# A change to a kernel

A Trainium2 kernel in Tile. Each change is traced through the code before it is run; then its result is given, and at the end why.

## The inputs

From the reference program:

~~~python
D_MODEL = 1024
BATCH = 1
SEQ = 256
DEPTH = 2
POOL_WINDOWS = (2, 4, 8, 16)
POOL_GROUP = 64
POOL_WIDTH = POOL_GROUP * len(POOL_WINDOWS)
ATTN_HEADS = 4
ATTN_HEAD_DIM = 64
ATTN_WIDTH = ATTN_HEADS * ATTN_HEAD_DIM
IDX_HEADS = 8
IDX_DIM = 64
TOPK_MAX = 256
Q_BLOCK = 128
HGRN_HEADS = 4
HGRN_EXPAND = 128
HGRN_HEAD_V = 128
HGRN_KW = HGRN_HEADS * HGRN_EXPAND
HGRN_VW = HGRN_HEADS * HGRN_HEAD_V
HGRN_CHUNK = 64
KEY_MAX = 1.0 - 1e-6
REL_BUCKETS = 32
REL_MAX_DIST = 128
D_FF = 2816
N_SUB = 3
DN_ALPHA = (2 * DEPTH) ** 0.25
DN_BETA = (8 * DEPTH) ** -0.25
LN_EPS = 1e-5
RMS_EPS = 1e-6
MIX_WIDTH = POOL_WIDTH + ATTN_WIDTH + HGRN_VW
MIX_IN_WIDTHS = (POOL_WIDTH, ATTN_WIDTH, ATTN_WIDTH, ATTN_WIDTH, IDX_HEADS * IDX_DIM, IDX_DIM, IDX_HEADS,
                 HGRN_KW, HGRN_KW, HGRN_VW, HGRN_VW, 3 * D_MODEL)
MIX_IN_WIDTH = sum(MIX_IN_WIDTHS)
MIX_SPLITS = tuple(int(s) for s in np.cumsum(MIX_IN_WIDTHS)[:-1])
GRID_W = 64
CTX_LEN = 256
N_ODD = DEPTH // 2
def setup_inputs(seed=0):
    out = dict(first_inputs(seed))
    for name, value in second_inputs(seed + 1).items():
        if name != "x":
            out[name + "_2"] = value
    return out
def setup_inputs(seed=0):
    import zlib
    import numpy as np
    out = dict(_drawn_inputs(seed))
    spreads = {}
    factors = {'b_ada': 4.404,
     'pool_scale': 8.0,
     'hgrn_lb': 8.0,
     'hgrn_norm_g': 8.0,
     'norm_ffn_g_2': 3.151,
     'ffn_conv_b_2': 7.749,
     'gla_ab_2': 8.0,
     'ml_conv_b_2': 8.0,
     'gla_norm_g_2': 7.296,
     'ml_norm_g_2': 4.635,
     'ssd_conv_b_2': 7.152,
     'ssd_d_2': 8.0,
     'ssd_norm_g_2': 3.626}
    for name, (base, spread) in spreads.items():
        noise = np.random.default_rng([zlib.crc32(name.encode()), seed]).standard_normal(out[name].shape)
        drawn = base * np.exp(spread * noise) if base else spread * noise
        out[name] = jnp.asarray(drawn.astype(out[name].dtype))
    for name, factor in factors.items():
        out[name] = (out[name] * factor).astype(out[name].dtype)
    return out
~~~

## The kernel

This version passes the check below. Parts that the changes do not touch are left out, as marked.

~~~python
import math
from contextlib import ExitStack
from itertools import chain, cycle, islice
import numpy as np
import concourse.bass as bass
import concourse.tile as tile
from concourse import mybir
from concourse._compat import with_exitstack
F32 = mybir.dt.float32
F32R = mybir.dt.float32r
U8 = mybir.dt.uint8
AF = mybir.ActivationFunctionType
OP = mybir.AluOpType
AX = mybir.AxisListType
T = 256
D = 1024
KT = 8
DFF = 2816
FT = DFF // 128
ALPHA = 4.0 ** 0.25
LEVELS = (2, 4, 8, 16, 32, 64, 128)
NEG = -3.0e38
# ... lines 23 to 29 stand in the diff
EVEN_OFF = dict(gq=0, gk=256, gv=512, gg=1024, mq=1536, mk=2048, mv=2560, mo=3072, mg=3584)
MIX_OFF = dict(a=0, q=256, k=512, v=768, qi=1024, ki=1536, wi=1600, hq=1608, hf=2120, hi=2632, hg=3144, gates=3656)
def _consts():
    u = np.arange(128)[:, None]
    t = np.arange(128)[None, :]
    f = lambda m: m.astype(np.float32)
    parts = dict(
        ident=f(u == t), flip=f(u + t == 127), off4=0.25 * f(u != t),
# ... lines 38 to 46 left out
        same = (u // L) == (t // L)
# ... lines 48 to 55 left out
    offs = {k: i * 128 for i, k in enumerate(parts)}
    both = dict(ones=np.ones((128, 128), np.float32), cf=f(u <= t), sf=f(u > t), cb=f(u >= t), sb=f(u < t))
    lev = np.concatenate(levf + levb + list(both.values()), axis=1)
    boffs = {k: 1792 + i * 128 for i, k in enumerate(both)}
# ... lines 60 to 76 left out
_COLV = (
    ("c", 8), ("c_2", 8), ("c_ctx_2", 8), ("b_ada", 144), ("ln_g", 48), ("ln_b", 48), ("mod_b_2", 96),
    ("norm_mix_g_2", 16), ("pool_scale", 4), ("ml_conv_b_2", 8), ("ffn_conv_w_2", 792), ("norm_ffn_g_2", 16), ("hgrn_norm_g", 8), ("gla_norm_g_2", 4),
# ... lines 80 to 82 left out
_COLO = {}
# ... lines 84 to 95 left out
class _K:
    def __init__(self, ctx, tc, I, out, dbg=None):
        self.ctx, self.tc, self.nc, self.I, self.out, self.dbg = ctx, tc, tc.nc, I, out, dbg or {}
        en = ctx.enter_context
        self.cp = en(tc.tile_pool(name="consts", bufs=1))
        self.wraw = en(tc.tile_pool(name="wraw", bufs=3))
        self.wsp = en(tc.tile_pool(name="wsplit", bufs=3))
        self.st = en(tc.tile_pool(name="stream", bufs=1))
        self.pp = en(tc.tile_pool(name="psum", bufs=2, space=bass.MemoryType.PSUM))
        self.dram = en(tc.tile_pool(name="scratch", bufs=1, space=bass.MemoryType.DRAM))
        self.gp = None
# ... lines 107 to 112 stand in the diff
            self.nc.gpsimd.dma_start(self.dbg[name], ap)
    def fill(self, units):
        self.credit += units
# ... lines 116 to 121 stand in the diff
    def weave(self, *gens):
        gens = [[g, n, 0] for g, n in gens]
        while gens:
            x = min(gens, key=lambda x: (x[2] + 0.5) / x[1])
            x[2] += 1
            try:
                next(x[0])
# ... lines 129 to 132 left out
    def mm(self, out, lhsT, rhs, start=True, stop=True):
        self.nc.tensor.matmul(out, lhsT, rhs, start=start, stop=stop)
    def ps(self, shape, tag="mm"):
        return self.pp.tile(shape, F32, tag=tag, name=tag, bufs=dict(mm=2, acc=3, aux=2, gv=1)[tag])
    def tt(self, out, a, b, op, eng=None):
        (eng or self.nc.vector).tensor_tensor(out=out, in0=a, in1=b, op=op)
    def mul(self, out, a, b, eng=None):
        self.tt(out, a, b, OP.mult, eng)
    def add(self, out, a, b, eng=None):
        self.tt(out, a, b, OP.add, eng)
    def sub(self, out, a, b, eng=None):
        self.tt(out, a, b, OP.subtract, eng)
    def stt(self, out, a, s, b, op0, op1, **kw):
        self.nc.vector.scalar_tensor_tensor(out, a, s, b, op0=op0, op1=op1, **kw)
    def ts(self, out, a, s1, s2=None, op0=OP.mult, op1=OP.bypass, eng=None):
        if s2 is None:
            (eng or self.nc.vector).tensor_scalar(out, a, s1, None, op0=op0)
        else:
            (eng or self.nc.vector).tensor_scalar(out, a, s1, s2, op0=op0, op1=op1)
    def act(self, out, a, f=AF.Copy, **kw):
        self.nc.scalar.activation(out, a, f, **kw)
    def silu2(self, out, p, th):
        self.act(th, p, AF.Tanh, scale=0.5)
        self.stt(out, th, 1.0, p, OP.add, OP.mult)
    def split(self, h, l, src, eng=None):
        self.act(h, src)
        self.sub(l, src, h.bitcast(F32), eng)
    def col(self, name, i, n=1):
        o = _COLO[name] + i
        return self.colv[:, o:o + n]
# ... lines 163 to 170 left out
    def rows(self, pool, src, n, tag, bufs=1):
        self.flush()
        t = pool.tile([128, n], F32, tag=tag, name=tag, bufs=bufs)
        self.nc.sync.dma_start(t, bass.AP(tensor=src.tensor, offset=src.offset, ap=[[0, 128], [1, n]]))
# ... lines 175 to 177 left out
    def setup(self):
        nc, I, cp = self.nc, self.I, self.cp
        self.small = cp.tile([128, _SMALL.shape[1]], F32, name="small")
        self.ones1 = cp.tile([128, 1], F32, name="ones1")
        nc.vector.memset(self.ones1, 1.0)
        self.ident = self.c("ident")
        self.mhalf = cp.tile([128, 8], F32, name="mhalf")
        nc.vector.memset(self.mhalf, -0.5)
        self.colv = cp.tile([128, _NCOL], F32, name="colv")
        self.cond = cp.tile([128, 24], F32, name="cond")
        with self.tc.tile_pool(name="start", bufs=4) as self.sup:
            self.mods = {(l, j): [cp.tile([128, 8], F32, name=f"m{q}{l}{j}") for q in "AB"] for l in range(2) for j in range(3)}
            self.gates = {k: self.dram.tile([1, D], F32, name=f"gate{k[0]}{k[1]}") for k in self.mods}
            loads = self.start_loads()
            next(loads)
            raw = self.sup.tile([128, 1, 128], F32, tag="vraw", name="vraw", bufs=1)
            self.vectors(0, 1, raw, [nc.scalar, nc.sync],
                         lambda: nc.scalar.dma_start(self.small[:, :128], I["c_small"][:, :128]))
# ... lines 196 to 202 stand in the diff
        raw = pool.tile([128, 16, 128], F32, tag="big", name="vraw", bufs=1)
        self.vectors(1, nb, raw, [nc.scalar])
        nc.sync.dma_start(self.small[:, 128:], I["c_small"][:, 128:])
        for n, k in (("hgrn_norm_g", 8), ("gla_norm_g_2", 4)):
            self.ts(self.col(n, 0, k), self.col(n, 0, k), 0.5)
        self.lev = cp.tile([128, _LEV.shape[1]], F32R, name="levr")
        self.mask = cp.tile([128, _MASK.shape[1]], U8, name="mask")
        for dst, src in ((self.lev, I["c_lev"]), (self.mask, I["c_mask"])):
            n = dst.shape[1]
            for o in range(0, n, 1024):
                m = min(1024, n - o)
# ... lines 214 to 228 stand in the diff
            src, o, r = self.I[name], _COLO[name], 0
            while r < size:
                b, q = divmod(o + r, 128)
                n = min(128 - q, size - r)
                m = (size - r) // 128 if n == 128 and b0 <= b else 1
                if b0 <= b < b1:
                    s = bass.AP(tensor=src.tensor, offset=src.offset + r * 128, ap=[[128, n], [128 * 128, m], [1, 128]])
                    engs[0].dma_start(raw[q:q + n, b - b0:b - b0 + m], s)
                    engs = engs[1:] + engs[:1]
                r += n * m
        if loads is not None:
            loads()
        for b in range(b0, b1, 4):
            p = self.ps([128, 512], "aux")
            n = min(512, _NCOL - b * 128, (b1 - b) * 128)
            for o in range(0, n, 128):
# ... lines 245 to 274 stand in the diff
        w = self.I["w_ada"][0]
        for h in range(2):
            for c in (1, 0):
                c0 = c * D + h * 512
                for k0 in range(0, KT, 4):
                    raw = self.sup.tile([128, 4, 512], F32, tag="sraw", name="sraw", bufs=8)
                    self.nc.sync.dma_start(raw, w[k0 * 128:(k0 + 4) * 128, c0:c0 + 512].rearrange("(a p) n -> p a n", p=128))
                    self.start += [(h, c, k0 + i, raw[:, i]) for i in range(4)]
                    yield
        self.x = self.st.tile([128, 2, D], F32, tag="r", name="r", bufs=1)
        self.nc.sync.dma_start(self.x, self.by_t(self.I["x"][0]))
    def start_mod(self, A, B):
        p = self.ps([128, 2, 8], "acc")
        for i, (h, c, k, raw) in enumerate(self.start):
            s = self.cond[:, k:k + 1]
            o = lambda j: p[:, c, h * 4 + j:h * 4 + j + 1]
            if k == 4:
                for j in range(4):
                    self.mm(o(j), raw[:, j * 128:(j + 1) * 128], s, i + j == 4, False)
            elif k == 0:
                acc = self.sup.tile([128, 512], F32, tag="sacc", name="sacc", bufs=4)
                self.act(acc, raw, AF.Copy, scale=s)
            else:
                self.stt(acc, raw, s, acc, OP.mult, OP.add)
            if k == KT - 1:
                for j in range(4):
# ... lines 301 to 325 stand in the diff
            late()
    def load(self, src, shape, prep=None):
        a, n = shape
        raw = self.wraw.tile([128, 2048], F32, tag="raw", name="raw")
        r = raw[:, :a * n].rearrange("p (a n) -> p a n", a=a)
        if prep is not None:
            prep(r)
        else:
            self.nc.sync.dma_start(r, src)
# ... lines 335 to 352 left out
    def kcols(self, w, c0, n):
        return w[:, c0:c0 + n].rearrange("(k p) n -> p k n", p=128)
    def prod_T(self, p, W, hT, ks=range(KT)):
        for k in ks:
            self.mm3(p, (W[0][:, k], W[1][:, k]), (hT.h[:, k], hT.l[:, k]), k == ks[0], k == ks[-1])
    def dense_T(self, hT, w, c0, n, evac, prep=None):
        for b in range(0, n, 256):
            m = min(256, n - b)
            r = self.load(self.kcols(w, c0 + b, m) if prep is None else None, (KT, m), prep)
# ... lines 362 to 368 left out
    def dense_rows(self, hT, w, c0, n, evac, prep=None):
        for b in range(0, n, 256):
            m = min(256, n - b)
            r = self.load(self.kcols(w, c0 + b, m) if prep is None else None, (KT, m), prep)
            ps = [self.ps([128, 256]) for _ in range(2)]
            for k0 in (0, 4):
                W = self.wsplit(r[:, k0:k0 + 4])
                for t in range(2):
                    s = slice(t * 128, t * 128 + 128)
                    for k in range(4):
                        kk = k0 + k
                        self.mm3(ps[t][:, :m], (hT.h[:, kk, s], hT.l[:, kk, s]), (W[0][:, k], W[1][:, k]),
                                 kk == 0, kk == KT - 1)
# ... lines 382 to 390 left out
        acc = {}
# ... lines 392 to 413 left out
        for k0 in range(0, KT, 2):
            p = self.ps([128, 2, T], "aux")
# ... lines 416 to 430 left out
        self.ts(out, var, eps, None, op0=OP.add)
# ... lines 432 to 434 left out
    def ffn(self, hT, w_in, w_out, post, tail, more):
        with self.tc.tile_pool(name="ffn", bufs=1) as fp:
            G = fp.tile([128, FT, T], F32R, name="gh")
            L = fp.tile([128, FT, T], F32R, name="gl")
            for j in range(0, FT, 2):
                rg = self.load(self.kcols(w_in, j * 128, 256), (KT, 256))
                ru = self.load(self.kcols(w_in, DFF + j * 128, 256), (KT, 256))
                more(fp, j)
                for i in range(2):
                    p = self.ps([128, 2, T])
                    m = slice(i * 128, i * 128 + 128)
                    for q, r in enumerate((rg, ru)):
# ... lines 447 to 450 left out
                    self.mul(g, s, p[:, 1])
                    self.split(G[:, j + i], L[:, j + i], g)
                    self.fill(2)
            self.run(self.dense_out(_Pair(G, L), FT, w_out, post()))
            tail(fp)
    def post_ln(self, i, x, Grow):
        r = self.st.tile([128, 2, D], F32, tag="r", name="r", bufs=1)
        stats = self.st.tile([128, 2, 2, 6], F32, tag="stats", name="stats", bufs=2)
        self.nc.sync.dma_start(r, x)
        G = self.rows(self.st, Grow, D, "G")
        for t in range(2):
            self.ts(r[:, t], r[:, t], ALPHA)
        def evac(h, t, acc):
            s = slice(h * 512, h * 512 + 512)
            u = self.tmp([128, 512])
            self.mul(u, acc, G[:, s])
            self.add(r[:, t, s], r[:, t, s], u)
            self.nc.vector.bn_stats(stats[:, t, h, :], r[:, t, s])
        def finish():
            mv = self.st.tile([128, 2, 4], F32, tag="mv", name="mv", bufs=2)
            for t in range(2):
                self.nc.vector.bn_aggr(mv[:, t, 0:2], stats[:, t])
                self.rstd(mv[:, t, 2:3], mv[:, t, 1:2], 1e-5)
                self.stt(mv[:, t, 3:4], mv[:, t, 0:1], -1.0, mv[:, t, 2:3], OP.mult, OP.mult)
                s = slice(0, 512)
                self.act(r[:, t, s], r[:, t, s], AF.Identity, scale=mv[:, t, 2:3], bias=mv[:, t, 3:4])
                s = slice(512, D)
                self.ts(r[:, t, s], r[:, t, s], mv[:, t, 2:3], mv[:, t, 3:4], OP.mult, OP.add)
            xn = self.dram.tile([128, 2, D], F32, name=f"xn{i}")
            def out(eng=self.nc.gpsimd):
                for h in range(2):
                    s = slice(h * 512, h * 512 + 512)
                    gb = self.st.tile([128, 2, 512], F32, tag="G", name="lngb", bufs=1)
                    for j, v in enumerate(("ln_g", "ln_b")):
                        src = self.I[v][i // 3, i % 3, s]
                        self.nc.sync.dma_start(gb[:, j], bass.AP(tensor=src.tensor, offset=src.offset, ap=[[0, 128], [1, 512]]))
                    for t in range(2):
                        self.mul(r[:, t, s], r[:, t, s], gb[:, 0], eng)
                        self.add(r[:, t, s], r[:, t, s], gb[:, 1], eng)
                        if i < 5:
                            self.nc.sync.dma_start(xn[:, t, s], r[:, t, s])
            return r, xn, out
        return evac, finish
    def first_mod(self, l, j):
# ... lines 495 to 508 stand in the diff
            self.operand(0)
            for i in range(n):
# ... lines 511 to 522 stand in the diff
            self.dump(f"x{(i - 1) // 3}{(i - 1) % 3}", x)
        st = {}
# ... lines 525 to 530 stand in the diff
            self.cur = st["f"]()
            if nxt:
                self.operand(i + 1)
            for part in PARKED[i] if i < len(PARKED) else ():
                self.run(self.park(part, pool))
        def more(pool, step):
# ... lines 537 to 552 left out
    def mix_setup(self):
        nc, I = self.nc, self.I
# ... lines 555 to 559 left out
        p = self.ps([128, 512], "aux")
        self.mm(p[:4, :384], oh[:32, 384:388], oh[:32, :384])
        row = self.tmp([128, 512])
        self.act(row[:4, :384], p[:4, :384])
        self.relrow = d = self.dram.tile([4, 384], F32, name="relrow")
        nc.sync.dma_start(d, row[:4, :384])
    def bias_setup(self):
        nc, d = self.nc, self.relrow
        hank = self.st.tile([128, 4, T], F32, tag="G", name="hank", bufs=1)
        nc.sync.dma_start(hank, bass.AP(tensor=d.tensor, offset=d.offset + 1, ap=[[1, 128], [384, 4], [1, T]]))
        for h in range(2):
            p = self.ps([128, 512], "aux")
            self.mm(p, self.c("flip"), hank[:, 2 * h:2 * h + 2].rearrange("p a b -> p (a b)"))
            self.act(self.relb[:, 2 * h:2 * h + 2].rearrange("p a b -> p (a b)"), p)
    def lower_bound(self):
        nc, I = self.nc, self.I
        e = self.st.tile([128, 2, 512], F32, tag="G", name="lbe", bufs=1)
        src = I["hgrn_lb"]
        nc.sync.dma_start(e, bass.AP(tensor=src.tensor, offset=src.offset, ap=[[0, 128], [512, 2], [1, 512]]))
# ... lines 579 to 584 left out
        self.mul(e, e, m[:, None, :].to_broadcast([128, 2, 512]))
        self.add(m, e[:, 0], e[:, 1])
        self.sub(m, m, e[:, 0])
        self.ts(self.omlb, m, -1.0, 1.0, OP.mult, OP.add)
    def mixer(self, l, hT, post, tail, more):
        I = self.I
        w = I["mix_w_in"][l]
        sgd = self.dram.tile([128, 24, T], F32, name=f"sg{l}")
        with self.tc.tile_pool(name="mix", bufs=1) as mp:
            YH = mp.tile([128, KT, T], F32R, name="yh")
            YL = mp.tile([128, KT, T], F32R, name="yl")
            with self.tc.tile_pool(name="mixin", bufs=1) as hp:
# ... lines 597 to 603 left out
            with self.tc.tile_pool(name="merge", bufs=1) as gp:
# ... lines 605 to 619 left out
        I = self.I
# ... lines 621 to 635 left out
                p2 = self.ps([128, T], "aux")
# ... lines 637 to 680 left out
            p = self.ps([128, 2, 2, 2, 64], "acc")
# ... lines 682 to 693 left out
                p = self.ps([128, 2, 128], "acc")
# ... lines 695 to 699 left out
    def hgrn_in(self, l, hT, w, hp):
        nc = self.nc
        key = hp.tile([128, 2, 512], F32, tag="key", name="hkey", bufs=1)
# ... lines 703 to 712 left out
        self.act(v, v, AF.Ln, scale=-1.0, bias=1.0)
# ... lines 714 to 720 left out
            p = self.ps([128, 2, T], "aux")
# ... lines 722 to 739 left out
                    p = self.ps([128, 512], "acc")
# ... lines 741 to 762 left out
            p = self.ps([128, 128], "acc")
            self.mm(p, Z[:, 0, 7], Z[:, 1, 7])
            self.act(S[:, 2], p)
            po = self.ps([128, 2, 128], "acc")
# ... lines 767 to 774 left out
    def head_norm(self, p, mult, eps=1e-6):
# ... lines 776 to 804 left out
        self.run(self.dense_T(hT, w, 0, 72, ev, prep=prep))
        self.run(self.dense_T(hT, w, MIX_OFF["qi"], 512, lambda i, p: self.act(qi[:, i], p)))
        p = self.ps([128, 2, 8], "aux")
# ... lines 808 to 811 left out
    def attention(self, a, hT, w, ap, YH, YL):
# ... lines 813 to 818 left out
        for t in (1, 0):
# ... lines 820 to 825 left out
                    p = self.ps([128, 2, T], "aux")
# ... lines 827 to 845 left out
            self.ts(sc[:, :n], sc[:, :n], LOWEST, None, OP.is_equal)
            self.ts(sc[:, :n], sc[:, :n], 1.0, BIG, OP.subtract, OP.mult)
# ... lines 848 to 850 left out
        yield from self.dense_T(hT, w, MIX_OFF["q"], 512, lambda i, p: self.act(qk[:, i], p))
        yield from self.dense_rows(hT, w, MIX_OFF["v"], 256, lambda b, m, t, p: self.act(v[:, t, b:b + m], p))
        for t in (1, 0):
            n = 128 * (t + 1)
            tok = slice(t * 128, t * 128 + 128)
            sc = scs[t]
            lg = ap.tile([128, 4, T], F32, tag="lg", name="lg", bufs=1)
            for a in range(2):
                p = self.ps([128, 2, T], "aux")
                for j in range(2):
                    self.mm(p[:, j, :n], q[half(a), j, tok], kk[half(a), j, :n])
                self.stt(lg[:, a:4:2, :n], p[:, :, :n], 64 ** -0.5, self.relb[:, a:4:2, T - n:], OP.mult, OP.add)
# ... lines 863 to 865 left out
            for h in range(4):
                self.act(lg[:, h, :n], lg[:, h, :n], AF.Exp, bias=mx[:, 0, h:h + 1], accum_out=mx[:, 1, h:h + 1])
            nc.vector.reciprocal(mx[:, 2], mx[:, 1])
            for h in range(4):
                self.ts(lg[:, h, :n], lg[:, h, :n], mx[:, 2, h:h + 1])
            yield
            yb = self.ps([128, 2, 128], "aux")
            for h in range(4):
                p = self.ps([128, T], "aux")
                pt = ap.tile([128, T], F32, tag="pt", name="pt", bufs=2)
                for s in range(t + 1):
                    nc.tensor.transpose(p[:, s * 128:(s + 1) * 128], lg[:, h, s * 128:(s + 1) * 128], self.ident)
# ... lines 878 to 884 left out
    def pool_mix(self, l, hT, w, ap, YH, YL):
        nc, I = self.nc, self.I
        a = ap.tile([128, 2, T], F32, name="pa")
        yield from self.dense_rows(hT, w, MIX_OFF["a"], 256, lambda b, m, t, p: self.act(a[:, t, b:b + m], p))
# ... lines 889 to 893 left out
        for j in range(2):
# ... lines 895 to 897 left out
            for g in range(2):
                o = slice(g * 64, g * 64 + 64)
                gs = slice((2 * j + g) * 64, (2 * j + g) * 64 + 64)
                self.mm(p[o, 0:128], a[:, 0, gs], band[:, 3 * g])
                self.mm(p[o, 128:T], a[:, 0, gs], band[:, 3 * g + 2], True, False)
                self.mm(p[o, 128:T], a[:, 1, gs], band[:, 3 * g + 1], False, True)
            f = self.tmp([128, T], "g")
            nc.vector.tensor_copy(f, p)
            p2 = self.ps([128, T])
            self.mm(p2, pw[:, j], f)
            f2 = self.tmp([128, T], "silu")
# ... lines 909 to 934 stand in the diff
    def square_sums(self, x):
        ss = self.st.tile([128, 2, 2], F32, tag="rss", name="rss", bufs=4)
        for t in range(2):
            for h in range(2):
                self.square_sum(x[:, t, h * 512:(h + 1) * 512], ss[:, t, h:h + 1])
        return ss
    def rms(self, ss):
# ... lines 942 to 944 left out
        self.ts(v, v, 1.0 / D, None)
        self.rstd(v, v, 1e-6)
        return v
    def rms_rows(self, x, ss, n):
        v = self.rms(ss)
        for t in range(2):
            self.act(n[:, t, :512], x[:, t, :512], AF.Copy, scale=v[:, t:t + 1])
            self.ts(n[:, t, 512:], x[:, t, 512:], v[:, t:t + 1])
    def gated(self, r, G, ss=None):
        def evac(h, t, acc):
            s = slice(h * 512, h * 512 + 512)
            u = self.tmp([128, 512])
            self.mul(u, acc, G[:, s])
# ... lines 958 to 961 left out
    def softlogs(self, zs, spaces):
        for z, a in zip(zs, spaces):
            self.stt(a, z, -1.0, z, OP.mult, OP.min)
        for a in spaces:
            self.act(a, a, AF.Exp)
        for a in spaces:
            self.act(a, a, AF.Ln, bias=1.0)
        for z, a in zip(zs, spaces):
            self.stt(z, z, 0.0, a, OP.min, OP.subtract)
    def conv3(self, p, wname, w0, stride, bname, bi, out, pool):
# ... lines 972 to 974 left out
        self.act(out, p, AF.Identity, scale=self.col(wname, w0 + stride), bias=self.col(bname, bi))
        self.act(u, p)
        self.stt(v(out)[:, :, 1:], v(u)[:, :, :T - 1], self.col(wname, w0), v(out)[:, :, 1:], OP.mult, OP.add)
        self.stt(v(out)[:, :, :T - 1], v(u)[:, :, 1:], self.col(wname, w0 + 2 * stride), v(out)[:, :, :T - 1], OP.mult, OP.add)
        self.silu2(out, out, u)
    def gla_in(self, o, hT, s, gp, ep):
        nc, I = self.nc, self.I
# ... lines 982 to 989 left out
        self.add(one, self.ident[:, 16:17], self.ident[:, 48:49])
        yield from self.dense_T(hT, w, 0, 80, lambda i, p: self.act(r1T[:80], p[:80], AF.Identity, bias=one[:80]), prep=prep)
        o["qT"] = qT = gp.tile([128, 2, T], F32, tag="gq", name="gq", bufs=1)
        o["kT"] = kT = gp.tile([128, 2, T], F32, tag="gk", name="gk", bufs=1)
        vs = self.sp.tile([128, 2, D], F32, tag="big", name="gvsil", bufs=1)
        o["v"], o["sil"] = v, sil = vs[:, :, 0:512], vs[:, :, 512:D]
# ... lines 996 to 1001 left out
        o["gates"] = gates = ep.tile([128, 2, 16], F32, tag="mgates", name="mgates", bufs=2)
        gb = self.rows(gp, I["ml_gate_b_2"][0], 16, "gateb")
        p = self.ps([128, 2, 16], "aux")
# ... lines 1005 to 1017 left out
            p = [self.ps([128, 256], "aux") for _ in range(2)]
# ... lines 1019 to 1033 left out
    def gla(self, o, s, gp, Y):
# ... lines 1035 to 1039 left out
        for j in range(2):
# ... lines 1041 to 1046 left out
            for qc, kc, d in dirs:
                Z = gp.tile([128, 2, 8, 128], F32, tag="gz", name="gz", bufs=1)
                cs = slice(d * 256 + j * 128, d * 256 + j * 128 + 128)
                for t in range(2):
                    late = t == (1 - d)
                    mm2 = lambda p, c, tt, a, b: (self.mm(p, lah[:, tt, cs], c, a, False),
                                                  self.mm(p, lal[:, tt, cs], c, False, b))
                    p = self.ps([128, 512], "acc")
                    mm2(p, self.lev[:, d * 896:d * 896 + 512], t, True, True)
                    self.act(Z[:, t, 0:4].rearrange("p a b -> p (a b)"), p, AF.Exp)
                    p = self.ps([128, 512], "acc")
# ... lines 1058 to 1060 left out
                    p = self.ps([128, 128], "acc")
# ... lines 1062 to 1087 left out
                    p = self.ps([128, 128], "acc")
# ... lines 1089 to 1093 left out
                    p = self.ps([128, 2, 128], "acc")
# ... lines 1095 to 1097 left out
                    p = self.ps([128, 256], "acc")
# ... lines 1099 to 1106 left out
                po = self.ps([128, 2, 128], "acc")
# ... lines 1108 to 1130 left out
        nc, I = self.nc, self.I
# ... lines 1132 to 1148 left out
    def mlstm(self, o, s, ep, Y, big):
        nc = self.nc
        qT, kT, v1, gates = (o[k] for k in ("mq", "mk", "v1", "gates"))
# ... lines 1152 to 1156 left out
        rows = []
        for d in range(2):
            p = self.ps([128, 2, T], "aux")
# ... lines 1160 to 1175 left out
            p = self.ps([128, 2, 3, 4], "aux")
# ... lines 1177 to 1194 left out
        for h in range(4):
# ... lines 1196 to 1203 left out
                p = self.ps([128, 2, 128], "aux")
# ... lines 1205 to 1209 left out
            for d in range(2):
                if s:
                    kw = krw[:, 1].rearrange("p (t c) -> p t c", t=2)
                    for t in range(2):
                        self.act(kw[:, t], kr[:, t], AF.Copy, scale=ecols[:, t, 1, d, h:h + 1])
                    pst = self.ps([128, 130], "aux")
# ... lines 1216 to 1219 left out
                pe = self.ps([128, 3, 128], "aux")
                bc = self.onehot[:, h:h + 1].to_broadcast([4, 128])
                far = slice(b * 128, b * 128 + 128)
                sc = self.wr("sb" if d else "sf")
                for i in range(2):
                    self.mm(pe[:, 0:2], bc, rows[d][:, i], i == 0, False)
                    self.mm(pe[:, 2], bc, rows[d][:, i, far], False, False)
# ... lines 1227 to 1229 left out
                self.act(E[:, 0:2], pe[:, 0:2], AF.Exp, bias=cols[:, a, 0, d, h:h + 1])
                self.act(E[:, 2], pe[:, 2], AF.Exp, bias=cols[:, b, 0, d, h:h + 1])
                self.mul(E[:, 0:2].rearrange("p a b -> p (a b)"), E[:, 0:2].rearrange("p a b -> p (a b)"), pq[:, a])
                self.mul(E[:, 2], E[:, 2], pq[:, b, far])
                pn = self.ps([128, 2, 130], "gv")
# ... lines 1235 to 1239 left out
                else:
                    nc.vector.tensor_copy(nd[:, :, d], pn)
                    pi = self.ps([128, 2, 130], "gv")
                    for t in range(2):
                        self.mm(pi[:, t], qT[:, h, t * 128:(t + 1) * 128], self.ml_state[:, d, h])
                    for t in range(2):
                        self.stt(nd[:, t, d], pi[:, t], ecols[:, t, 1, d, h:h + 1], nd[:, t, d], OP.mult, OP.add)
# ... lines 1247 to 1249 left out
            self.stt(den, dn, -1.0, dn, OP.mult, OP.max)
            self.tt(den, den, ecols[:, :, 0, :, h], OP.max)
            nc.vector.reciprocal(den, den)
            self.mul(nd[:, :, :, 0:128], nd[:, :, :, 0:128], den[:, :, :, None].to_broadcast([128, 2, 2, 128]))
            self.add(nd[:, :, 0, 0:128], nd[:, :, 0, 0:128], nd[:, :, 1, 0:128])
            sg = o["sig"][:, :, h * 128:h * 128 + 128]
            self.stt(sg, sg, 1.0, nd[:, :, 0, 0:128], OP.add, OP.mult)
# ... lines 1257 to 1260 left out
            self.ts(ss, ss, 1.0 / 128, None)
            self.rstd(ss, ss, 4e-6)
            self.mul(sg, sg, ss[:, :, None].to_broadcast([128, 2, 128]))
            for _ in self.rows_to_T(sg, [self.col("ml_norm_g_2", h)], lambda k: Y(4 + h), "aux"):
                pass
            yield
    def load_rows(self, pool):
        self.crows = n = pool.tile([128, 2, D], F32, tag="big", name="nc", bufs=1)
# ... lines 1269 to 1276 stand in the diff
        self.hc_park = self.dram.tile([128, KT, T], F32, name="hcp")
        self.nc.sync.dma_start(self.hc_park, f)
    def load_context(self, pool, hp):
        f = pool.tile([128, KT, T], F32, tag="big", name="hcf", bufs=1)
        self.hc = self.pair(hp, KT, T, "hc")
        self.nc.sync.dma_start(f, self.hc_park)
        for k in range(0, KT, 4):
            self.split(self.hc.h[:, k:k + 4], self.hc.l[:, k:k + 4], f[:, k:k + 4])
    def park(self, i, pool):
        w = self.I["even_w_in_2"][0]
        i, o = divmod(i, 2)
        if i + o == 0:
            self.ml_park = [self.dram.tile([128, 4, T], F32, name=f"ml{q}") for q in "qkv"]
        dst = self.ml_park[i]
        if i < 2:
            def ev(k, p):
# ... lines 1293 to 1295 left out
                if i:
                    self.ts(out, out, 128 ** -0.5 / 4)
                self.nc.sync.dma_start(dst[:, k], out)
            yield from self.dense_T(self.hc, w, EVEN_OFF["mq"] + i * 512 + o * 256, 256, ev)
        else:
# ... lines 1301 to 1304 left out
            yield from self.dense_rows(self.hc, w, EVEN_OFF["mv"] + o * 256, 256, ev)
    def even_latents(self, n):
# ... lines 1307 to 1314 left out
        self.to_T(n, *self.mods2[0, 0, 0], self.hl)
        yield
    def even(self, xc):
        nc, I = self.nc, self.I
        hc, hl = self.hc, self.hl
        with self.tc.tile_pool(name="even", bufs=1) as ep:
# ... lines 1321 to 1324 left out
            nc.vector.tensor_copy(self.onehot, self.ident[0:4, 0:4])
            self.lowest = ep.tile([128, 128], F32R, name="lowest")
            self.ts(self.lowest, self.ident, -BIG)
            c, l = {}, {}
            with self.tc.tile_pool(name="gla", bufs=1) as gp:
                n = gp.tile([128, 2, D], F32, tag="gz", name="nl", bufs=1)
# ... lines 1331 to 1336 left out
                self.run(self.gla_in(l, hl, 0, gp, ep))
# ... lines 1338 to 1357 left out
            with self.tc.tile_pool(name="late", bufs=1) as lp:
# ... lines 1359 to 1377 left out
    def conv_ffn(self, layer, ss, xc=None):
        nc, I = self.nc, self.I
        w = I["ffn_w_up_2"][layer]
        cw = lambda dy, dx, i: self.col("ffn_conv_w_2", layer * 396 + (dy * 3 + dx) * 44 + i)
        ns = 1 if xc is None else 2
        r, hT = self.r, self.hl if ns == 1 else self.hT
        out_ss = self.st.tile([128, 2, 2], F32, tag="rss", name="rss", bufs=4)
        with self.tc.tile_pool(name="cffn", bufs=1) as fp:
# ... lines 1386 to 1446 left out
        nc, I = self.nc, self.I
# ... lines 1448 to 1452 left out
        p = self.ps([128, 4, 64], "aux")
# ... lines 1454 to 1481 left out
            p2 = self.ps([128, 4, 128], "gv")
# ... lines 1483 to 1489 left out
        p = self.ps([128, 4, 128], "gv")
# ... lines 1491 to 1494 left out
    def odd_group(self, o, g, K, gp, Y, big):
# ... lines 1496 to 1523 left out
        for t in range(2):
            tok = slice(t * 128, t * 128 + 128)
            p = self.ps([128, 128], "aux")
# ... lines 1527 to 1535 left out
            for hq in range(2):
                h0 = g * 8 + hq * 4
                pe = self.ps([128, 512], "aux")
# ... lines 1539 to 1553 left out
                for a in range(4):
                    c0 = (hq * 4 + a) * 64
# ... lines 1556 to 1569 left out
            self.ts(ss, ss, 1.0 / 512, None)
            self.rstd(ss, ss, 4e-6)
            self.ts(z[:, t], z[:, t], ss)
            yield
        for _ in self.rows_to_T(z, [self.col("ssd_norm_g_2", g * 4 + k) for k in range(4)], lambda k: Y[:, g * 4 + k], "aux"):
            yield
    def odd(self):
        nc, I = self.nc, self.I
        hT = self.hT
        with self.tc.tile_pool(name="odd", bufs=1) as gp:
# ... lines 1580 to 1584 left out
            for _ in range(3):
                next(first)
# ... lines 1587 to 1591 left out
            next(first)
            K["dsk"] = self.rows(gp, I["ssd_d_2"][0], 32, "dsk")
            K["wendc"], K["wend"], K["ecum"], K["etot"] = wendc, wend, ecum, etot = (
                t_("wendc"), t_("wend"), t_("ecum"), t_("etot"))
            p = self.ps([128, 2, 64], "aux")
            q = [slice(d * 32, d * 32 + 32) for d in range(2)]
# ... lines 1598 to 1601 left out
            self.stt(wendc, wendc, 0.25, dtc, OP.mult, OP.mult)
            p = self.ps([128, 3, 2, 64], "aux")
            for d in range(2):
                for i, c in enumerate((("cf", "sf"), ("cb", "sb"))[d]):
# ... lines 1606 to 1610 left out
            self.stt(wend, wend, 0.25, dt, OP.mult, OP.mult)
            self.run(first)
# ... lines 1613 to 1618 left out
            G = self.rows(self.st, self.gates2[1, 0, 0], D, "G")
# ... lines 1620 to 1623 left out
            self.weave((self.odd_group(o, 3, K, gp, Y, "mm"), 14), (islice(out, 5), 3))
            split(12)
            self.run(out)
        return ss
    def second_block(self):
        xc = self.dram.tile([128, 2, D], F32, name="xc")
        with self.tc.tile_pool(name="second", bufs=1) as self.sp:
            with self.tc.tile_pool(name="evenT", bufs=1) as self.hp:
# ... lines 1632 to 1638 stand in the diff
                self.lo_pool = 5
                ss, css = self.even(xc)
            self.dump("s000", self.r)
            self.dump("s100", xc)
            with self.tc.tile_pool(name="restT", bufs=1) as hp:
                self.hT = self.pair(hp, KT, 2 * T, "hT")
                self.hl, self.hc = self.hT.tokens(slice(0, T)), self.hT.tokens(slice(T, 2 * T))
                self.context(xc, css, self.mods2[0, 1, 1])
                self.layers(xc, ss)
    def layers(self, xc, ss):
# ... lines 1649 to 1660 left out
        for t in range(2):
            for h in range(2):
                s = slice(h * 512, h * 512 + 512)
                self.stt(r[:, t, s], r[:, t, s], v[t], G[:, s], OP.mult, OP.mult)
                self.nc.sync.dma_start(self.by_t(self.out[0])[:, t, s], r[:, t, s])
@with_exitstack
def _body(ctx, tc, I, out, dbg=None):
    k = _K(ctx, tc, I, out, dbg)
    k.gctx = tc.tile_pool(name="gemv", bufs=2, side="right")
    k.gp = k.gctx.__enter__()
# ... lines 1671 to 1673 left out
_INS = (
    "x", "c", "w_ada", "b_ada", "ln_g", "ln_b", "ffn_w_in", "ffn_w_out", "mix_w_in", "pool_w", "pool_scale", "rel_bias",
    "hgrn_lb", "hgrn_norm_g", "w_branch", "w_out", "c_2", "ctx_2", "c_ctx_2", "mod_w_2", "mod_b_2", "norm_mix_g_2",
    "norm_ffn_g_2", "final_norm_g_2", "ffn_w_up_2", "ffn_conv_w_2", "ffn_conv_b_2", "ffn_w_down_2", "even_w_in_2",
# ... lines 1678 to 1681 left out
def kernel(**inputs):
    import concourse.bacc as _bacc
    from concourse.bass_utils import run_bass_kernel_spmd as _run
    nc = _bacc.Bacc("TRN2", target_bir_lowering=False, num_devices=1)
    arrays, I = {}, {}
# ... lines 1687 to 1689 left out
        I[name] = nc.dram_tensor(f"in_{name}_dram", a.shape, mybir.dt.from_np(a.dtype), kind="ExternalInput").ap()
    out = nc.dram_tensor("out_0_dram", (1, T, D), F32, kind="ExternalOutput").ap()
# ... lines 1692 to 1695 left out
~~~

## The check

Each version is built for the chip and then run in the instruction-level simulator with its race detector on. The run must end, and the outputs must be finite and agree with the reference within bounds. A version can fail by a data race, a semaphore race, a deadlock, NaN or inf, wrong values, a read of memory that it has not written, or a refusal by the build. The simulator fills memory that was never written with NaN and refuses most reads of bytes that still belong to an earlier tile. Tile gives a tile its slot at its first write; tiles of one tag take their slots in the order in which the code first writes them, while other ready work may be reordered; a deadlock over slots is found when the kernel is built.

## Change 1, to the kernel above

~~~diff
--- before.py
+++ after.py
@@ -23,7 +23,7 @@
 LOWEST = -3.4e38
 BIG = 1.0e30
 WINDOWS = (2, 4, 8, 16)
-PACE = (6, 6.5, 8, 7, 7.5, 6.5)
+PACE = (4.2, 5.4, 4.2, 4.2, 4, 4.2)
 LO_POOL = (4, 4, 4, 4, 4, 5)
 PARKED = ((), (0,), (1, 2), (3, 4), (5,))
 FIRST_PARKED = [bool(x) for x in PARKED].index(True)
@@ -107,6 +107,7 @@
         self.nsplit = 0.0
         self.lo_pool = 4
         self.filler, self.credit, self.pace = iter(()), 0, 6
+        self.ready = set()
         self.late = None
     def dump(self, name, ap):
         if name in self.dbg:
@@ -116,6 +117,9 @@
         while self.credit >= self.pace:
             self.credit -= self.pace
             next(self.filler, None)
+    def need(self, gen, key):
+        while key not in self.ready:
+            next(gen)
     def run(self, gen):
         for _ in gen:
             pass
@@ -196,7 +200,7 @@
             self.run(loads)
             self.act(self.cond, self.col("c", 0, 24), AF.Silu)
             self.start_mod(*self.mods[0, 0])
-        self.filler = self.all_mods()
+        self.single, self.double = self.single_mods(), self.double_mods()
     def more_setup(self, pool):
         nc, I, cp = self.nc, self.I, self.cp
         nb = -(-_NCOL // 128)
@@ -214,15 +218,12 @@
                 raw = self.gp.tile([128, 1024], F32, tag="graw", name="craw", bufs=3)
                 nc.sync.dma_start(raw[:, :m], src[:, o:o + m])
                 nc.vector.tensor_copy(dst[:, o:o + m], raw[:, :m])
-    def all_mods(self):
-        second = self.second_mods()
+    def single_mods(self):
         for k in self.mods:
-            if k == (1, 0):
-                yield from islice(second, 5)
             if k != (0, 0):
                 yield from self.first_mod(*k)
             yield from self.first_gate(*k)
-        yield from second
+        yield from self.second_single()
     def vectors(self, b0, b1, raw, engs, loads=None):
         nc = self.nc
         for name, size in _COLV:
@@ -245,30 +246,62 @@
                 m = min(128, n - o)
                 nc.tensor.transpose(p[:, o:o + m], raw[:m, b - b0 + o // 128], self.ident[:m, :m])
             nc.vector.tensor_copy(self.colv[:, b * 128:b * 128 + n], p[:, :n])
-    def gemv(self, w, c0, conds):
+    def gemv(self, w, c0, cd):
         self.flush()
-        accs = [self.gp.tile([128, 512], F32, tag=f"acc{i}", name=f"acc{i}", bufs=1) for i in range(len(conds))]
+        acc = self.gp.tile([128, D], F32, tag="acc", name="acc", bufs=1)
+        for k in range(KT):
+            raw = self.gp.tile([128, D], F32, tag="graw", name="graw", bufs=3)
+            self.nc.sync.dma_start(raw, w[k * 128:(k + 1) * 128, c0:c0 + D])
+            s = self.cond[:, cd + k:cd + k + 1]
+            if k == 0:
+                self.act(acc, raw, AF.Copy, scale=s)
+            else:
+                self.stt(acc, raw, s, acc, OP.mult, OP.add)
+            if k == 3:
+                yield
+        return acc
+    def gemv_sum(self, w, c0, cd):
+        acc = yield from self.gemv(w, c0, cd)
+        p = self.ps([128, 8], "gv")
+        for k in range(8):
+            self.mm(p[:, k:k + 1], acc[:, k * 128:(k + 1) * 128], self.ones1)
+        return p
+    def gemv_cols(self, w, c0, cd, bias, out, plus=0.0):
+        p = yield from self.gemv_sum(w, c0, cd)
+        self.stt(out, p, plus, bias, OP.add, OP.add)
+        yield
+    def gemv2(self, w, c0):
+        p = self.ps([2, 512], "gv")
+        cond = self.cond[:, 8:24].rearrange("p (s k) -> p k s", s=2)
         for k0 in range(0, KT, 2):
             raw = self.gp.tile([128, 2, 512], F32, tag="graw", name="graw", bufs=3)
             self.nc.sync.dma_start(raw, w[k0 * 128:(k0 + 2) * 128, c0:c0 + 512].rearrange("(a p) n -> p a n", p=128))
             for a in range(2):
-                k = k0 + a
-                for acc, cd in zip(accs, conds):
-                    s = self.cond[:, cd + k:cd + k + 1]
-                    if k == 0:
-                        self.act(acc, raw[:, a], AF.Copy, scale=s)
-                    else:
-                        self.stt(acc, raw[:, a], s, acc, OP.mult, OP.add)
-        return accs
-    def gemv_cols(self, w, c0, conds, bias, outs, plus=0.0):
+                self.mm(p, cond[:, k0 + a], raw[:, a], k0 + a == 0, k0 + a == KT - 1)
+            if k0 == 2:
+                yield
+        return p
+    def gemv2_cols(self, w, c0, bias, outs, plus):
         for h in range(2):
             s = slice(h * 4, h * 4 + 4)
-            accs = self.gemv(w, c0 + h * 512, conds)
-            p = self.ps([128, 2, 4], "gv")
-            for i, (acc, out) in enumerate(zip(accs, outs)):
-                for k in range(4):
-                    self.mm(p[:, i, k:k + 1], acc[:, k * 128:(k + 1) * 128], self.ones1)
-                self.stt(out[:, s], p[:, i], plus, bias[:, s], OP.add, OP.add)
+            p = yield from self.gemv2(w, c0 + h * 512)
+            row = self.gp.tile([2, 512], F32, tag="grow", name="grow", bufs=1)
+            self.act(row, p)
+            q = self.ps([128, 4, 2], "gv")
+            for k in range(4):
+                self.nc.tensor.transpose(q[:, k], row[:, k * 128:(k + 1) * 128], self.ident[:2, :2])
+            for i, out in enumerate(outs):
+                self.stt(out[:, s], q[:, :, i], plus, bias[:, s], OP.add, OP.add)
+            yield
+    def gemv2_rows(self, w, c0, bias, out):
+        for h in range(2):
+            s = slice(h * 512, h * 512 + 512)
+            row = self.gp.tile([2, 512], F32, tag="grow", name="grow", bufs=1)
+            src = bias[s]
+            self.nc.sync.dma_start(row, bass.AP(tensor=src.tensor, offset=src.offset, ap=[[0, 2], [1, 512]]))
+            p = yield from self.gemv2(w, c0 + h * 512)
+            self.add(row, p, row)
+            self.nc.sync.dma_start(out[:, s], row)
             yield
     def start_loads(self):
         self.start = []
@@ -301,25 +334,18 @@
                     self.mm(o(j), acc[:, j * 128:(j + 1) * 128], self.ones1, False, i == len(self.start) - 1 and j == 3)
         for c, out, plus in ((1, A, 1.0), (0, B, 0.0)):
             self.stt(out, p[:, c], plus, self.col("b_ada", c * 8, 8), OP.add, OP.add)
-    def gemv_rows(self, w, c0, conds, bias, out, scale=1.0, plus=0.0):
-        n = len(conds)
-        for h in range(2):
-            accs = self.gemv(w, c0 + h * 512, conds)
-            p = self.ps([128, 2, 4], "gv")
-            u = self.gp.tile([128, 2, 4], F32, tag="gu", name="gu", bufs=2)
-            for i, acc in enumerate(accs):
-                for k in range(4):
-                    self.mm(p[:, i, k:k + 1], acc[:, k * 128:(k + 1) * 128], self.ones1)
-                self.stt(u[:, i], p[:, i], plus, bias[:, h * 4:h * 4 + 4], OP.add, OP.add)
-            def rest(h=h, u=u):
-                q = self.ps([8, 128], "gv")
-                r = self.gp.tile([8, 128], F32, tag="gr", name="gr", bufs=2)
-                self.nc.tensor.transpose(q[:4 * n], u.rearrange("p i k -> p (i k)")[:, :4 * n], self.ident)
-                self.ts(r[:4 * n], q[:4 * n], scale)
-                for i in range(n):
-                    self.nc.sync.dma_start(out[i, h * 512:h * 512 + 512].rearrange("(k p) -> k p", p=128), r[4 * i:4 * i + 4])
-            self.late = rest
-            yield
+    def gemv_rows(self, w, c0, cd, bias, out, scale=1.0, plus=0.0):
+        p = yield from self.gemv_sum(w, c0, cd)
+        u = self.gp.tile([128, 8], F32, tag="gu", name="gu", bufs=2)
+        self.stt(u, p, plus, bias, OP.add, OP.add)
+        def rest():
+            q = self.ps([8, 128], "gv")
+            r = self.gp.tile([8, 128], F32, tag="gr", name="gr", bufs=1)
+            self.nc.tensor.transpose(q, u, self.ident)
+            self.ts(r, q, scale)
+            self.nc.sync.dma_start(out[0].rearrange("(k p) -> k p", p=128), r)
+        self.late = rest
+        yield
     def flush(self):
         late, self.late = self.late, None
         if late is not None:
@@ -495,14 +521,16 @@
         A, B = self.mods[l, j]
         w, i = self.I["w_ada"][l], l * 3 + j
         for c, out, plus in ((1, A, 1.0), (0, B, 0.0)):
-            yield from self.gemv_cols(w, (j * 3 + c) * D, [0], self.col("b_ada", l * 72 + (j * 3 + c) * 8, 8), [out], plus)
+            yield from self.gemv_cols(w, (j * 3 + c) * D, 0, self.col("b_ada", l * 72 + (j * 3 + c) * 8, 8), out, plus)
         u = self.gp.tile([128, 8], F32, tag="mu", name="mu", bufs=1)
         self.mul(u, A, self.col("ln_b", i * 8 - 8, 8))
         self.add(B, B, u)
         self.mul(A, A, self.col("ln_g", i * 8 - 8, 8))
+        self.ready.add(("mod", l, j))
     def first_gate(self, l, j):
         c = (j * 3 + 2) * D
-        yield from self.gemv_rows(self.I["w_ada"][l], c, [0], self.col("b_ada", l * 72 + (j * 3 + 2) * 8, 8), self.gates[l, j], 0.5, 1.0)
+        yield from self.gemv_rows(self.I["w_ada"][l], c, 0, self.col("b_ada", l * 72 + (j * 3 + 2) * 8, 8), self.gates[l, j], 0.5, 1.0)
+        self.ready.add(("gate", l, j))
     def first_block(self, n):
         self.cur = (self.x, self.by_t(self.I["x"][0]), None)
         with self.tc.tile_pool(name="first", bufs=1) as self.fbp:
@@ -511,12 +539,14 @@
                 self.sub_block(i, self.hT, i + 1 < n)
     def operand(self, i, hT=None):
         self.hT = self.pair(self.fbp, KT, T, "hT") if hT is None else hT
+        if i:
+            self.need(self.single, ("mod", *divmod(i, 3)))
         self.to_T(self.cur[0], *self.mods[divmod(i, 3)], self.hT)
     def sub_block(self, i, hT, nxt, before=None):
         I = self.I
         l, j = divmod(i, 3)
         self.lo_pool = LO_POOL[i]
-        self.pace = PACE[i]
+        self.pace, self.filler = PACE[i], self.double if j == 1 else self.single
         n, x, out = self.cur
         if i:
             out()
@@ -525,6 +555,7 @@
         def post():
             if before is not None:
                 before()
+            self.need(self.single, ("gate", l, j))
             evac, st["f"] = self.post_ln(i, x, self.gates[l, j][0])
             return evac
         def tail(pool):
@@ -909,26 +940,37 @@
             self.ts(f2, p2, self.col("pool_scale", l * 2 + j))
             self.split(YH[:, j], YL[:, j], f2)
             yield
-    def second_mods(self):
-        I = self.I
+    def double_mods(self):
         self.mods2, self.gates2 = {}, {}
-        for layer in range(2):
-            w = I["mod_w_2"][layer]
-            for j, (c, g) in enumerate(((0, "norm_mix_g_2"), (3, "norm_ffn_g_2"))):
-                ns = 1 if layer and j else 2
-                M = self.cp.tile([128, 2, 2, 8], F32, name=f"mod2{layer}{j}")
-                for q, cc, plus in ((0, c + 1, 1.0), (1, c, 0.0)):
-                    yield from self.gemv_cols(w, cc * D, [8, 16][:ns], self.col("mod_b_2", layer * 48 + cc * 8, 8),
-                                              [M[:, s, q] for s in range(ns)], plus)
-                for s in range(ns):
-                    self.mul(M[:, s, 0], M[:, s, 0], self.col(g, layer * 8, 8))
-                    self.mods2[layer, j, s] = (M[:, s, 0], M[:, s, 1])
-                cc = c + 2
-                ns = 1 if layer else 2
-                rows = self.dram.tile([ns, D], F32, name=f"gates2{layer}{j}")
-                for s in range(ns):
+        for layer, j in ((0, 0), (0, 1), (1, 0)):
+            w, b = self.I["mod_w_2"][layer], self.I["mod_b_2"][layer]
+            M = self.cp.tile([128, 2, 2, 8], F32, name=f"mod2{layer}{j}")
+            for q, cc, plus in ((0, j * 3 + 1, 1.0), (1, j * 3, 0.0)):
+                yield from self.gemv2_cols(w, cc * D, self.col("mod_b_2", layer * 48 + cc * 8, 8), [M[:, s, q] for s in range(2)], plus)
+            for s in range(2):
+                self.mul(M[:, s, 0], M[:, s, 0], self.col(("norm_mix_g_2", "norm_ffn_g_2")[j], layer * 8, 8))
+                self.mods2[layer, j, s] = (M[:, s, 0], M[:, s, 1])
+            self.ready.add(("mod2", layer, j))
+            if layer == 0:
+                cc = j * 3 + 2
+                rows = self.dram.tile([2, D], F32, name=f"gates2{layer}{j}")
+                for s in range(2):
                     self.gates2[layer, j, s] = rows[s]
-                yield from self.gemv_rows(w, cc * D, [8, 16][:ns], self.col("mod_b_2", layer * 48 + cc * 8, 8), rows)
+                yield from self.gemv2_rows(w, cc * D, b[cc * D:cc * D + D], rows)
+    def second_single(self):
+        w = self.I["mod_w_2"][1]
+        col = lambda cc: self.col("mod_b_2", 48 + cc * 8, 8)
+        M = self.cp.tile([128, 2, 8], F32, name="mod211")
+        def gate(j):
+            rows = self.dram.tile([1, D], F32, name=f"gates21{j}")
+            self.gates2[1, j, 0] = rows[0]
+            return self.gemv_rows(w, (j * 3 + 2) * D, 8, col(j * 3 + 2), rows)
+        yield from gate(0)
+        for q, cc, plus in ((0, 4, 1.0), (1, 3, 0.0)):
+            yield from self.gemv_cols(w, cc * D, 8, col(cc), M[:, q], plus)
+        self.mul(M[:, 0], M[:, 0], self.col("norm_ffn_g_2", 8, 8))
+        self.mods2[1, 1, 0] = (M[:, 0], M[:, 1])
+        yield from gate(1)
     def square_sum(self, x, ss):
         junk = self.tmp([128, x.shape[-1]])
         self.act(junk, x, AF.Square, accum_out=ss)
@@ -1269,8 +1311,7 @@
         self.nc.sync.dma_start(n, self.by_t(self.I["ctx_2"][0]))
         self.rms_rows(n, self.square_sums(n), n)
     def even_context(self, pool):
-        while (0, 0, 1) not in getattr(self, "mods2", ()):
-            next(self.filler)
+        self.need(self.double, ("mod2", 0, 0))
         f = pool.tile([128, KT, T], F32, tag="hcf", name="hcf", bufs=1)
         self.hc = self.pair(pool, KT, T, "hc")
         self.to_T(self.crows, *self.mods2[0, 0, 1], self.hc, f)
@@ -1632,7 +1673,8 @@
                 self.hl = self.pair(self.hp, KT, T, "hl")
                 self.operand(5, self.hl)
                 self.sub_block(5, self.hl, False, lambda: self.load_context(self.sp, self.hp))
-                self.run(self.filler)
+                self.run(self.single)
+                self.run(self.double)
                 self.flush()
                 self.gctx.__exit__(None, None, None)
                 self.r = self.cur[0]
~~~

### Trace

1. Hunks in order.
- `PACE` falls from 6 to 8 down to 4 to 5.4. It alters how often `fill` advances a generator.
- `self.ready` and `need` are new. They are host-side sets and loops.
- `all_mods` is split into `single_mods` and `double_mods`.
- `gemv` now makes one [128,1024] `acc` (bufs=1) and takes eight `graw` tiles (bufs=3), with a yield after k=3. `gemv_sum` uses a `gv` PSUM tile.
- `gemv2`, `gemv2_cols` and `gemv2_rows` are new. They use a [2,512] `gv` accumulation, `graw`, and a `grow` tile [2,512].
- `gemv_rows` uses [128,8] sums, and `gr` drops to bufs=1.
- `first_mod` and `first_gate` add keys to `ready`. `operand`, `post` and `even_context` call `need`.
- `sub_block` picks `self.double` for j == 1 and `self.single` otherwise.
- `second_single` makes the layer 1 gates and `mod211`. The tail runs both generators.

2. Are the new matmul operands legal? `cond[:, 8:24].rearrange("p (s k) -> p k s", s=2)` indexed by k gives [128,2] with step 8, and `raw[:, a]` is [128,512]. The output [2,512] F32 is 2048 bytes, exactly one bank. The contraction over 128 partitions sums w[k*128+p, n] * cond, with s=0 from column 8 (`c_2`) and s=1 from column 16 (`c_ctx_2`). Start is true at k=0 and stop at k=7. Legal and correct.

3. Transposes in `gemv2_cols`: `row[:, k*128:(k+1)*128]` is [2,128], the identity is [2,2], and the output `q[:, k]` is [128,2]. Column h*4+k of `out` reads `q[:, k, i]`, which matches `bias[:, s]`. The four transposes share a bank, each with nothing to accumulate, so clearing the written bits costs nothing. The same holds for the eight one-column matmuls in `gemv_sum`.

4. `gemv2_rows`: `row` is filled by a DMA with `[[0, 2],[1, 512]]`, and then `self.add(row, p, row)` reads one PSUM and one SBUF tensor. The Trainium skill's PSUM page limits a VectorE instruction to one PSUM tensor input, and that is kept. The bias slice `b[cc*D:cc*D+D]` is the right part of `mod_b_2`. The result goes to `rows` [2,1024] by halves.

5. Do the names exist before they are read? `self.gates2` is created on the first `next` of `double_mods`, but `second_single` writes `self.gates2[1, j, 0]`. The latter comes after 2 + 5*6 = 32 yields of `single`. Double first advances in sub-block 1. Single by then has had only the steps of sub-block 0, and `FFN` there prints 22 * 2 = 44 credits, about 10 steps at 4.2, plus any in unprinted lines. `even_context` also forces `("mod2", 0, 0)` before part 0 is parked at i=1. The order is kept by a wide margin.

6. Coverage of `mods2` and `gates2`: double gives (0,0), (0,1), (1,0) for both s and the gates of layer 0. Single gives (1,1,0) and the gates (1,0,0), (1,1,0). The old code also had `ns = 1 if layer and j`, and only s=0 for layer 1 gates. The same set exists. cc values 4 and 3 with columns `48 + cc*8` equal the old ones, and `col("norm_ffn_g_2", 8, 8)` is layer 1.

7. Does a gate row reach DRAM in the code before it is read? `ready.add(("gate", l, j))` runs on the next step after `self.late = rest`. `post_ln` calls `rows`, which calls `flush` before the DMA. The final `self.flush()` stands after both runs and before `gctx.__exit__`. Closed.

8. Space of `gemv`: `graw` stays 3 * 4096, and `acc` 4096 replaces two of 2048. `grow` adds 2048 and `gr` gives back 512. Growth is about 1.5 KiB; the total cannot be formed.

9. `gv` has one slot, and `gemv2` yields at `if k0 == 2` with `p` half accumulated. What if another `gv` tile is first written there? `flush` from `rows` would do so: `q` waits for `p`'s release, and the later matmuls of `p` need only `graw` tiles, which `rest` does not take. Later ready work may overtake, so this alone closes.

10. What if `single` advances while `double` is paused at k0 == 2? Take single through a `gemv_sum`: its `p'` waits for the `gv` slot. The following gemv's `acc` (bufs=1) waits for the matmuls of `p'`. Its raws k=0,1,2 fill the three `graw` slots and cannot be read, since `self.act(acc, raw...)` is blocked. Its raw k=3, and then double's raws for k0=4 and 6, need a `graw` slot. Those raws are first written later in the code, so they stay behind. Double's `p` never finishes, which is a cycle. Two or three single steps suffice.

11. Is double ever paused there when `single` is used? Yields of double alternate: odd counts are the middle of a `gemv2`, even counts are its end. (0,0) takes 8 yields for the columns, so the key `("mod2", 0, 0)` is added in the ninth `next`, which goes on into `gemv2_rows` and stops at an odd point. If `need` is the last thing to move double in sub-block 1, the cycle is real.

12. Further steps of double in sub-block 1 come from `fill` at pace 5.4 in the mixer. Those `fill` calls, and the lines of `more` where `even_context` is called, are left out. The parity when sub-block 2 switches to `single` therefore cannot be counted. The same question arises at the switch from sub-block 4 to 5, unless double (12+12+8 = 32 yields) or single (32+8 = 40 yields) has ended by then.

13. Does single necessarily move after sub-block 1? With about 10 steps from the printed credits of sub-block 0, `("mod", 0, 2)` arrives on the 13th `next`, and sub-block 2 fills from single in any case. So an odd double count at the end of sub-block 1 gives a deadlock, and an even one does not.

14. In the final runs, `self.run(self.single)` precedes `self.run(self.double)`. With double at an even count or ended, nothing holds `gv` and both finish. An odd count there matters only if single still has a gemv and a half left. The separate paces read as set by counts of these steps, but no printed line enforces parity.

15. Weighing: values, shapes, coverage and gate order close. The riskiest new access is the `gv` tile held over the yield at `k0 == 2`, which deadlocks at build if the unprinted step count is odd at a switch to `single`. No printed line shows that it is odd. No other fault was found, so the forecast leans to a pass, with deadlock as the main rival.

Verdict before the run: it passes the check (chance of passing: 60 in 100).

### Result

The version deadlocked.

~~~text
DeadlockException: Deadlock detected!
Tile gv_5835 (needed by I-5836, InstMatmult from kernel.py::138) is waiting for a slot of tag 'gv' (without tag= or offset=, a tile's tag is its name) of pool 'psum' (bufs=1); all of that tag's slots are held by gv_5577.
Tile acc_5975 (needed by I-5978, InstActivation from kernel.py::157) is waiting for a slot of tag 'acc' (without tag= or offset=, a tile's tag is its name) of pool 'gemv' (bufs=1); all of that tag's slots are held by acc_2404.
Tile graw_5985 (needed by I-5986, InstDMACopy from kernel.py::254) is waiting for a slot of tag 'graw' (without tag= or offset=, a tile's tag is its name) of pool 'gemv' (bufs=3); all of that tag's slots are held by graw_5976, graw_5979, graw_5982.
Tile aux_7937 (needed by I-7939, InstMatmult from kernel.py::445) is waiting for a slot of tag 'aux' (without tag= or offset=, a tile's tag is its name) of pool 'psum' (bufs=2); all of that tag's slots are held by aux_7917, aux_7927.
Tile wh_8278 (needed by I-8280, InstActivation from kernel.py::157) is waiting for a slot of tag 'wh' (without tag= or offset=, a tile's tag is its name) of pool 'wsplit' (bufs=3); all of that tag's slots are held by wh_8167, wh_8195, wh_8250.
Tile raw_8465 (needed by I-8466, InstDMACopy from kernel.py::360) is waiting for a slot of tag 'raw' (without tag= or offset=, a tile's tag is its name) of pool 'wraw' (bufs=3); all of that tag's slots are held by raw_8164, raw_8312, raw_8314.
If the tiles on a line above must be live at the same time, raise bufs= for their tag or give some of them another tag.
  line 1734, in kernel: with tile.TileContext(nc) as tc:
~~~

## Trying a fix

Steps 10 and 11 found it. Likely `gv_5577` is the paused `p` of `gemv2`, and `gv_5835` is `gemv_sum`'s. `acc_5975` waits behind `acc_2404`; `graw_5976`, `graw_5979` and `graw_5982` fill the ring, `graw_5985` waits. `gemv_sum` must finish a paused `gemv2` before taking `gv`, whoever advances `single`.

~~~diff
--- before.py
+++ after.py
@@ -109,4 +109,5 @@
         self.filler, self.credit, self.pace = iter(()), 0, 6
         self.ready = set()
+        self.half = False
         self.late = None
     def dump(self, name, ap):
@@ -263,4 +264,6 @@
     def gemv_sum(self, w, c0, cd):
         acc = yield from self.gemv(w, c0, cd)
+        if self.half:
+            next(self.double)
         p = self.ps([128, 8], "gv")
         for k in range(8):
@@ -280,5 +283,7 @@
                 self.mm(p, cond[:, k0 + a], raw[:, a], k0 + a == 0, k0 + a == KT - 1)
             if k0 == 2:
+                self.half = True
                 yield
+                self.half = False
         return p
     def gemv2_cols(self, w, c0, bias, outs, plus):
~~~

Every `gemv_sum` now takes `gv` after the paused `p` has its last matmuls and its read in the code, so no later `acc` or `graw` stands ahead of them. The resumed half always ends at a yield, so `next(self.double)` cannot run out. No tile is added. A `flush` over a paused `p` remains, which step 9 closes. Left to fear are the left-out users of `gv`, the space total, and faults that the deadlock hid; a pass is likelier. Chance of passing: 78 in 100.

The patched version passed the check.

The run confirms that finishing a paused `gemv2` before `gemv_sum` takes `gv` removes the deadlock for the check; the patched version was not run on a chip. The patch cures the fault. It keeps the pause and both generators. Only a product that `gemv_sum` finds paused is finished at once, with its second half written outside the credits. `rest`, reached through `flush`, still takes `gv` without this guard.

## Why change 1 failed

The deciding rule comes from the stated check and the message: tiles of one tag take slots in the code's order. A product paused with the only `gv` slot therefore must not have its remaining loads behind loads that wait on that slot and fill the three `graw` slots.

The old `gemv` summed in SBUF. Its callers wrote `gv` only after its last load, and no yield lay between the sums and their readers.

On a chip. The build stops while the instructions are being ordered, so no program exists and nothing reaches a chip.

The trace in hindsight. Step 15 went wrong. Step 10 had derived the exact cycle, yet the verdict treated a missing proof of an odd count as favourable. A pass needed double to stand at an even count wherever single still had enough work ahead, and no step showed that.

The printed code leaned the other way. In the failing version nothing beside `self.pace, self.filler = PACE[i], self.double if j == 1 else self.single` finishes a product. By step 11's own count, if `need` makes the ninth `next`, that step adds the key and stops at `if k0 == 2`, with `gv` held. Step 14's remark that the paces read "as set by counts" guessed at intent.

The recounts hold: 32 yields for double, 40 for single, the 13th `next` for `("mod", 0, 2)`, and about 1.5 KiB of growth. Steps 12, 13 and 15 looked only at the switches of `self.filler`. `post` and `operand` also call `self.need(self.single, ...)` while double is the filler, which advances single only if the key is not yet in `self.ready`; only then could the cycle close inside a sub-block too. Step 13's claim that an even count at the end of sub-block 1 gives no deadlock therefore also rests on those keys being in `self.ready` by then. The message does not name which of these places met it. The patched version guards `gemv_sum` itself, so it did not have to be known.

To carry over. When a generator yields while it holds the last free slot of a tag and another generator writes that tag, check whether the holder's remaining loads share a second tag with the other generator. If they do, if loads that wait on the first tag can fill the slots of the second, and if no line completes the holder before the other generator writes the first tag, rank the deadlock first rather than rely on step parity.
